# A change to a kernel

A Trainium2 kernel in raw Bass. Each change is traced through the code before it is run; then its result is given, and at the end why.

## The inputs

From the reference program:

~~~python
D_MODEL = 2048
BATCH = 1
SEQ = 128
DEPTH = 2
DEC_BATCH = 1
DEC_SEQ = 128
PAST_LEN = 128
GRID_W = 64
N_MIXERS = 2
NA_HEADS = 16
NA_HEAD_DIM = D_MODEL // NA_HEADS
NA_WIN_ROWS = 8
NA_WIN_COLS = 16
GLA_HEADS = 4
GLA_KEY_DIM = D_MODEL // 2
GLA_VAL_DIM = D_MODEL
GLA_DK = GLA_KEY_DIM // GLA_HEADS
GLA_DV = GLA_VAL_DIM // GLA_HEADS
GLA_GATE_RANK = 16
GLA_GATE_NORM = 16.0
GLA_CHUNK = 64
D_FF = 4 * D_MODEL
ROPE_THETA = 10000.0
EPS = 1e-6
ATTN_Q_BLOCK = 128
N_NA_LAYERS = (DEPTH + 1) // 2
N_GLA_LAYERS = DEPTH // 2
NEG_INF = -1e30
kernel_name = 'hybrid_natten_gla_diffusion_step'
_drawn_inputs = setup_inputs
def setup_inputs(seed: int = 0) -> dict:
    key = jax.random.key(seed)
    ks = jax.random.split(key, 24)
    nrm = lambda k, shape, s: jax.random.normal(k, shape, jnp.float32) * s
    d = D_MODEL
    return {
        'x_prompt': nrm(ks[0], (BATCH, SEQ, d), 1.0),
        'x_sample': nrm(ks[1], (DEC_BATCH, DEC_SEQ, d), 1.0),
        'cache_na_k': nrm(ks[2], (DEC_BATCH, N_NA_LAYERS, NA_HEADS, PAST_LEN, NA_HEAD_DIM), 1.0),
        'cache_na_v': nrm(ks[3], (DEC_BATCH, N_NA_LAYERS, NA_HEADS, PAST_LEN, NA_HEAD_DIM), 1.0),
        'state_gla': nrm(ks[4], (DEC_BATCH, N_GLA_LAYERS, 2, GLA_HEADS, GLA_DK, GLA_DV), 1.0),
        'c': nrm(ks[5], (DEC_BATCH, d), 1.0),
        'c_ctx': nrm(ks[6], (d,), 1.0),
        'w_ada': nrm(ks[7], (DEPTH, d, 6 * d), 0.5 * d ** -0.5),
        'b_ada': nrm(ks[8], (DEPTH, 6 * d), 0.01),
        'norm_g': 1.0 + nrm(ks[9], (DEPTH, 4, d), 0.01),
        'w_qkv_na': nrm(ks[10], (N_NA_LAYERS, d, 3 * d), d ** -0.5),
        'w_o_na': nrm(ks[11], (N_NA_LAYERS, d, d), d ** -0.5),
        'rpb_na': nrm(ks[12], (N_NA_LAYERS, NA_HEADS, 2 * NA_WIN_ROWS - 1, 2 * NA_WIN_COLS - 1), 0.1),
        'w_qkvg_gla': nrm(ks[13], (N_GLA_LAYERS, d, 2 * GLA_KEY_DIM + 2 * GLA_VAL_DIM), d ** -0.5),
        'w_a1_gla': nrm(ks[14], (N_GLA_LAYERS, 2, d, GLA_GATE_RANK), d ** -0.5),
        'w_a2_gla': nrm(ks[15], (N_GLA_LAYERS, 2, GLA_GATE_RANK, GLA_KEY_DIM), GLA_GATE_RANK ** -0.5),
        'b_a_gla': nrm(ks[16], (N_GLA_LAYERS, 2, GLA_KEY_DIM), 0.1),
        'g_head_gla': 1.0 + nrm(ks[17], (N_GLA_LAYERS, GLA_DV), 0.01),
        'w_o_gla': nrm(ks[18], (N_GLA_LAYERS, GLA_VAL_DIM, d), GLA_VAL_DIM ** -0.5),
        'w1_mlp': nrm(ks[19], (DEPTH, d, D_FF), d ** -0.5),
        'w2_mlp': nrm(ks[20], (DEPTH, D_FF, d), D_FF ** -0.5),
    }
def setup_inputs(seed=0):
    import zlib
    import numpy as np
    out = dict(_drawn_inputs(seed))
    spreads = {}
    factors = {'state_gla': 15.741,
     'norm_g': 3.66,
     'rpb_na': 4.019,
     'g_head_gla': 64.0,
     'cache_na_k': 8.0,
     'cache_na_v': 8.0}
    for name, (base, spread) in spreads.items():
        noise = np.random.default_rng([zlib.crc32(name.encode()), seed]).standard_normal(out[name].shape)
        drawn = base * np.exp(spread * noise) if base else spread * noise
        out[name] = __import__('jax').numpy.asarray(drawn.astype(out[name].dtype))
    for name, factor in factors.items():
        out[name] = (out[name] * factor).astype(out[name].dtype)
    return out
~~~

## The kernel

This version passes the check below. Parts that the changes do not touch are left out, as marked.

~~~python
import concourse.bass as bass
from concourse import mybir
from contextlib import ExitStack
import numpy as np
P = 128
D = 2048
KC = D // P
TOK = 128
T2 = 2 * TOK
FF = 4 * D
HID_GROUPS = FF // D
ADA = 6 * D
UNIT_ROWS = 1024
UKC = UNIT_ROWS // P
UC = 256
# ... lines 16 to 23 left out
DK = 256
DV = 512
KEY = GLA_H * DK
CHUNK = 64
# ... lines 28 to 33 left out
ADA_BLOCKS = ADA // P
# ... lines 35 to 47 left out
    after = [s > t, s < t]
# ... lines 49 to 58 left out
def build_program(nc, x_prompt, x_sample, cache_na_k, cache_na_v, state_gla, c, c_ctx, w_ada, b_ada, norm_g,
# ... lines 60 to 70 left out
    with ctx:
# ... lines 72 to 89 left out
        CB = sb("CB", [P, 2048])
# ... lines 91 to 99 left out
        WINM = sb("WINM", [P, P])
# ... lines 101 to 108 left out
        YN = D // YC
# ... lines 110 to 128 left out
        FG = FC // P
# ... lines 130 to 139 left out
        M_MLP0 = M_WO0 + D // UC
        MLP_SLABS = 2 * HID_GROUPS * D // UC
        M_QKV1 = M_MLP0 + MLP_SLABS
# ... lines 143 to 145 left out
        NB = D // UC // 2
        A_QKV0 = 2 * D // UC
        QU = 4
        NA_UNITS = M_WO0 - M_REST
# ... lines 150 to 158 stand in the diff
        QV = FROM0 + QUADS0
        QS = QV + 1
        FROM1 = QS + 1
        A_QKV1 = A_MLP0 + HID_GROUPS * PU + 1
        A_WO1 = A_QKV1
        A_MLP1 = A_WO1 + 3
        A_END = 2 * ADA // UC
        BETWEEN = {0: A_MLP0 - 1, 1: A_QKV1 - 1, 2: A_MLP1 - 1}
        QUAD_UNITS = [A_WO0] + [A_MLP0 + SKIP0 + GU * g + PU for g in range(QUADS0)]
        QUAD_UNITS += [A_WO1 + SKIP, A_WO1 + SKIP + QU, A_MLP1 + SKIP_V, A_END - QU]
        assert A_MLP1 + SKIP_V + 2 * QU - 1 == A_END
# ... lines 170 to 189 left out
        mod_done = sem("mod_done")
        square_done = sem("square_done")
        hid_hi = sem("hid_hi")
        hid_done = sem("hid_done")
        h_ready = sem("h_ready")
        squared, crossed = sem("squared"), sem("crossed")
# ... lines 196 to 201 stand in the diff
        sumsq = sem("sumsq")
        std_ready = sem("std_ready")
        x_ready = sem("x_ready")
        xn_ready = sem("xn_ready")
# ... lines 206 to 210 left out
        ROWS_TB = psum[5]
# ... lines 212 to 217 left out
        GAIN_ROW = WINM[0:2 * KC, :]
# ... lines 219 to 222 left out
        gain_rows = nc.dram_tensor("gain_rows", [4, 2, D], f32, kind="Internal").ap()
        EVAC_INCS = (2, 2, 3, 1)
        gain_ready, gain_turned, gain_row = sem("gain_ready"), sem("gain_turned"), sem("gain_row")
        gain_stored, gain_in, y_gained = sem("gain_stored"), [sem(f"gain_in{n}") for n in range(YN)], sem("y_gained")
        diag_ready = sem("diag_ready")
# ... lines 228 to 234 stand in the diff
        FLUSHES = [(A_QKV0, 32, A_WO0, 0), (32, 40, 40 - SKIP0, FROM0), (40, 64, 64 - SKIP0 - 2 * QU, FROM0 + 2),
                   (64, 80, A_WO1, QS), (80, 88, 88 - SKIP_V, FROM1), (88, A_END, A_MLP1, FROM1 + QUADS1)]
        FLUSH_AT = {(0, 0): 0, (0, 3): 1, (1, 0): 2, (2, 0): 3, (2, 3): 4, (3, 0): 5}
        ROWS = CB[:, 512:1024]
        ROWSUM_T = CB[:, 1024:1024 + P]
        QROW, QROW_V = CB[:, 1152:1152 + UC], CB[:, 1792:1792 + UC]
        PICKS, PICKS_V = CB[:, 1408:1472], SCR[:, 2 * S4 + 3840:2 * S4 + 3904]
        QUADS_VB, QUADS_SB = psum[7], psum[4]
        XF = X[:, :, :].rearrange("p b n -> p (b n)")
        QN = QU * UC
        QACC = [XF[:, D + QN * b:D + QN * b + QN] for b in range(2)]
        QTILE = [XF[:, QN * q:QN * q + QN] for q in range(2)]
        x_park = nc.dram_tensor("x_park", [P, 2, D], f32, kind="Internal").ap()
        quad_in = [sem(f"quad_in{q}") for q in range(2)]
        quad_step, quad_summed = sem("quad_step"), sem("quad_summed")
# ... lines 250 to 255 stand in the diff
        x_parked, x_back, pick_ready = [sem("x_parked0"), sem("x_parked1")], sem("x_back"), sem("pick_ready")
        NORM_OF = ((0, 0, 1, 2), (1, 0, 3, 5), (2, 1, 1, 2), (3, 1, 3, 5))
        def rows_stored(a):
            return a * 32 - A_QKV0 * 32
# ... lines 260 to 263 left out
        def output_base(m):
            return m + 4 * NB * (HID_GROUPS - 1) + 2 * NB
        def evacuated(m0, n, b):
            return m0 * 2 + (4 + 2 * sum(EVAC_INCS[:n]) + EVAC_INCS[n] * (b + 1))
# ... lines 268 to 309 left out
        def attention_tensor(pe, unit, feature_body, token_body, ada_rows):
# ... lines 311 to 355 left out
            def between(r):
                h, before = HEAD_AT.get(r), PROBS_AT.get(r)
                def point(q):
                    if q == 0 and before is not None:
                        turn_probs(before)
                    if q == 1:
                        if h is not None:
# ... lines 363 to 368 left out
                    if q == 2:
                        if h is not None:
                            cache_scores(h)
                        if before is not None:
# ... lines 373 to 394 left out
        def attention_scalar(act, split_hi, ada_row, store_row):
# ... lines 396 to 424 left out
            for r in range(SLABS):
                m, s = M_REST + r + 1, (M_REST + r + 1) % 2
                h, before = HEAD_AT.get(r), PROBS_AT.get(r)
                if before is not None:
                    turned_probs(before)
                heads = (TAIL, TAIL + 1) if r == LAST else () if h is None else (h,)
# ... lines 431 to 441 left out
                if before is not None and before % 4 == 3:
# ... lines 443 to 447 left out
        def attention_vector(dve, split_lo, evacuate, halves, quad_tile):
# ... lines 449 to 470 left out
            def evacuate_slab(r):
# ... lines 472 to 474 left out
                elif kind == "K":
                    how = lambda bank, b: halves(KR[j % 2][:, b, :], bank[:, :])
                else:
                    how = lambda bank, b: halves(OQ[:, 2 * j + b, :], bank[:, :])
                evacuate(M_REST + r, (M_REST + r) % 2, how)
            for r in range(SLABS):
                m, s = M_REST + r + 1, (M_REST + r + 1) % 2
                h, before = HEAD_AT.get(r), PROBS_AT.get(r)
                if r:
                    evacuate_slab(r - 1)
                    done = PROBS_AT.get(r - 1)
                    if done is not None and done % 4 == 3:
                        o_lo(done // 4)
                if 1 <= r <= KC:
                    quad_tile(0, r - 1, QUAD_SLOT[r - 1], (r - 1) // 2)
                split_lo(m, s, (0,))
                heads = (TAIL, TAIL + 1) if r == LAST else () if h is None else (h,)
                for x in heads:
                    maxima(x)
                if before is not None:
# ... lines 495 to 566 left out
        R_QK, R_ITEM, R_G = D // UC, D // UC + 2, 2 * D // UC
# ... lines 568 to 574 left out
        def gate_evacuated(g):
            if g >= GATES_WIDE:
                return slab_evacuated(R_G + g)
            return 4 + 2 * (M_QKV1 + R_G) + 2 * sum(GATE_INCS[:g // 2 + 1])
# ... lines 579 to 590 left out
        def gla_tensor(pe, unit, wide_unit, body, quad_rows):
# ... lines 592 to 604 left out
            def turns(n):
# ... lines 606 to 608 left out
                else:
                    pe.wait_ge(mod_done, 3)
# ... lines 611 to 633 left out
            def inner(n):
# ... lines 635 to 637 left out
                for d in range(2):
                    for j in range(2):
                        at = DK * d + P * j
                        mm(ATT_B[:, P * d:P * d + P], KDEC[:, at:at + P], QDEC[:, at:at + P], start=(j == 0),
                           stop=(j == 1))
                for d in range(2):
                    keys = slice(CHUNK * d, CHUNK * d + CHUNK)
                    q = CHUNK * (1 - d)
                    for j in range(2):
                        at = DK * d + P * j + q
                        end = mm(ATT_B[keys, P * d + q:P * d + q + CHUNK], KENDF[:, d, j, :], QDEC[:, at:at + CHUNK],
                                 start=(j == 0), stop=(j == 1))
                end.then_inc(sem("gla_att"), 1)
            def final_state(i, x):
# ... lines 652 to 654 left out
                elif i:
                    pe.wait_ge(gla_saved, 2 * i)
                else:
                    pe.wait_ge(quad_row, QV + 2)
# ... lines 659 to 674 left out
            def turn_out(h):
# ... lines 676 to 678 left out
                else:
                    pe.wait_ge(gla_saved, ITEMS)
                    pe.wait_ge(quad_row, QS + 2)
                for k in range(4 * h, 4 * h + 4):
                    bank = OUT_TB[2 * (h % 2) + (k % 4) // 2]
                    for s in range(2):
                        at = T2 * (k % 2) + TOK * s
                        end = turn(bank[:, at:at + TOK], VG[:, s, P * k:P * k + P], IDENT)
                end.then_inc(sem("gla_out_turned"), 1)
            def between(r):
                n = r - R_ITEM
                i, t = n // 2, n % 2
                def point(p):
                    if n == -1 and p == 1:
                        gates(0)
                    if n == -1 and p == 3:
                        quad_rows(QV, 3, QUADS_VB, PICKS_V)
                    if n == ITEMS and p == 1:
                        outer(n - 1)
                    if n == ITEMS and p == 2:
                        pe.wait_ge(sem("gla_exps"), ITEMS)
                        quad_rows(QS, 3, QUADS_SB, PICKS_V)
# ... lines 701 to 710 left out
                    if p == 1:
                        if t:
                            final_state(i, 2)
                        elif n:
# ... lines 715 to 727 left out
            for i in range(GLA_H):
                first = R_QK + 2 * i
                pe.wait_ge(bank_free, evacuated(M_QKV1 + R_QK, i - 2, 1) if i > 1 else (M_QKV1 + R_QK) * 2 + 2)
                points = [between(first), between(first + 1)]
# ... lines 732 to 735 left out
            for i in range(len(GATE_INCS)):
                first = R_G + 2 * i
                pe.wait_ge(bank_free, (M_QKV1 + R_G) * 2 + 2 + 2 * i)
                points = [between(first), between(first + 1)]
# ... lines 740 to 746 left out
        def gla_scalar(act, split_hi, quad_store):
# ... lines 748 to 791 left out
            for r in range(R_QK, 3 * D // UC):
# ... lines 793 to 797 left out
                if n == 0:
                    quad_store(QV, QUAD_UNITS[QV], QUADS_VB, QROW_V)
                if 0 <= n < ITEMS:
# ... lines 801 to 804 left out
                    elif n:
# ... lines 806 to 813 left out
                if n == ITEMS:
# ... lines 815 to 817 left out
                    quad_store(QS, QUAD_UNITS[QS], QUADS_SB, QROW_V)
# ... lines 819 to 828 left out
        def gla_vector(dve, link, split_lo, evacuate, value_tile, scan_tile):
# ... lines 830 to 835 left out
            def gate(n):
# ... lines 837 to 839 left out
                for d in range(2):
                    at = CHUNK - 1 + d
                    end = nc.vector.tensor_copy(
                        decay[:, d, :, 1 - d],
                        QDEC[:, DK * d:DK * d + DK].rearrange("p (j t) -> p j t", j=2)[:, :, at])
# ... lines 845 to 964 left out
        def gla_pool(pool, value_quad, quad_load, return_x):
            tt = nc.gpsimd.tensor_tensor
            linked = [0]
            def link(ins):
                linked[0] += 1
                ins.then_inc(sem("pool_own"), 1)
                pool.wait_ge(sem("pool_own"), linked[0])
            pool.wait_ge(hid_done, HID_GROUPS * KC + 2)
            pool.dma_start(CB[:, 0:768], t_gla).then_inc(sem("gla_in"), 16)
            link(nc.gpsimd.memset(CB[0:64, 768:768 + KEY], 0.0))
            for d in range(2):
                pool.dma_start(W2A[32 * d:32 * d + RANK, :], w_a2_gla[0, d]).then_inc(sem("gla_in"), 16)
                pool.dma_start(W2A[32 * d + RANK:32 * d + RANK + 1, :], b_a_gla[0, d:d + 1]).then_inc(
                    sem("gla_in"), 16)
            pool.wait_ge(x_ready, 16)
# ... lines 980 to 995 left out
            def rotate(i):
                pool.wait_ge(bank_free, slab_evacuated(R_QK + 2 * i + 1))
                for x in range(2):
                    pairs = QKB[i % 2][:, x, 1, :].rearrange("p (h x n) -> p h x n", h=2, x=2)
                    x1, x2 = pairs[:, :, 0, :], pairs[:, :, 1, :]
                    tt(ROT[0], x2, SIN, ALU.mult)
                    link(tt(ROT[1], x1, SIN, ALU.mult))
                    tt(x1, x1, COS, ALU.mult)
                    link(tt(x2, x2, COS, ALU.mult))
                    tt(x1, x1, ROT[0], ALU.subtract)
                    link(tt(x2, x2, ROT[1], ALU.add))
# ... lines 1007 to 1030 left out
        def _(sp):
# ... lines 1032 to 1039 left out
            def load_ada(a, layer, col, halves=range(2)):
                for u in halves:
                    sp.wait_ge(ada0_used if u == 0 else ada_done, a + 1)
                    src = w_ada[layer, u * UNIT_ROWS:(u + 1) * UNIT_ROWS, ds(col, UC)] \
                        .rearrange("(c p) n -> p c n", p=P)
                    sp.dma_start(ADW[:, u, :].rearrange("p (c n) -> p c n", c=UKC), src).then_inc(ada_in[u], 16)
            def stream(m, bodies, w, row, ada, a=0, layer=0, a_first=0):
                with sp.Fori(0, bodies) as i:
                    for s in range(2):
                        load_slab(i * 2 + (m + s), w, row, i * (2 * UC) + s * UC)
                        if s < ada:
                            load_ada(i * ada + (a + s), layer, i * (ada * UC) + (a + s - a_first) * UC)
# ... lines 1052 to 1105 left out
            load_ada(A_QKV0, 0, A_QKV0 * UC)
            for r in range(1, SLABS):
                load_slab(M_REST + r, wq0, 0, na_column(*ORDER[r]), 2 if r == 1 else 1)
                load_ada(A_QKV0 + r, 0, (A_QKV0 + r) * UC)
            def plan_ada(plan, first, layer, skip):
                def ada(halves):
                    if plan:
                        load_ada(first + plan[0], layer, (first + plan[0] + skip) * UC - layer * ADA, halves)
# ... lines 1114 to 1126 stand in the diff
                        if s == 1:
                            unit_ada(i, 0)
                for n in range(YN):
# ... lines 1130 to 1136 stand in the diff
                mlp_group(g, 0, M_MLP0, A_MLP0, 1)
            mlp_group(HID_GROUPS - 1, 0, M_MLP0, A_MLP0, 1, True)
            wq1 = w_qkvg_gla[0]
            for n in range(YN):
# ... lines 1141 to 1153 left out
            with sp.Fori(len(GATE_INCS), NB) as i:
# ... lines 1155 to 1159 left out
            with sp.Fori(0, HID_GROUPS) as g:
                mlp_group(g, 1, M_MLP1, None, 1)
# ... lines 1162 to 1167 left out
        def _(pe):
# ... lines 1169 to 1174 left out
            def unit(m, s, u, passes, quarter=None, between=None):
# ... lines 1176 to 1180 left out
                if quarter:
                    for part in range(2):
                        quarter(2 * u + part)
                        for number, body in enumerate(passes):
                            if part == 0 and number and number == low_from:
                                pe.wait_ge(lo_done, m * 2 + u + 3)
                            for b in range(2):
# ... lines 1188 to 1194 left out
                                elif number == low_from and part and b:
                                    end.then_inc(unit0_used, 1)
                    return
                for b in range(2):
# ... lines 1199 to 1201 left out
                    for number, body in enumerate(passes):
                        if b == 0 and number and number == low_from:
                            pe.wait_ge(lo_done, m * 2 + u + 3)
                        for k in range(UKC):
                            first, last = u == 0 and k == 0, u == 1 and k == UKC - 1
                            end = body(bank, hi, lo, b, UKC * u + k, k, first, last)
                    if u == 1:
                        end.then_inc(block_done, 1)
                    elif b == 1:
# ... lines 1211 to 1213 left out
            def features_out(act):
                def high(bank, hi, lo, b, kc, k, first, last):
                    return mm(bank[:, 0:2 * T2], hi[:, k, P * b:P * b + P], act[:, kc, 0:2 * T2], start=first, stop=False)
                def low(bank, hi, lo, b, kc, k, first, last):
                    return mm(bank[:, 0:T2], lo[:, k, P * b:P * b + P], act[:, kc, 0:T2], start=False, stop=last)
                return high, low
            def tokens_out(act):
                def body(bank, hi, lo, b, kc, k, first, last):
                    xh = act[:, kc, TOK * b:TOK * b + TOK]
                    xl = act[:, kc, T2 + TOK * b:T2 + TOK * b + TOK]
                    mm(bank[:, 0:UC], xh, hi[:, k, :], start=first, stop=False)
# ... lines 1225 to 1240 left out
            def quad_rows(q, times, bank=ROWS_TB, picks=PICKS):
                pe.wait_ge(quad_step, q * KC + (KC + 1))
                pe.wait_ge(quad_row, q + 1)
                pe.wait_ge(pick_ready, 2 * times)
                for b in range(2):
                    for j in range(QU):
                        end = mm(bank[32 * j:32 * j + 32, 0:UC], picks[:, 32 * b:32 * b + 32], QACC[b][:, UC * j:UC * j + UC],
                                 start=(b == 0), stop=(b == 1))
                end.then_inc(quad_summed, 1)
# ... lines 1250 to 1253 left out
            def step(m, s, body, ada=None, filled=None, banks_read=None):
                for u in range(2):
                    unit(m, s, u, body, filled)
                    if ada is not None and u == 0:
# ... lines 1258 to 1260 left out
            def stream(m, bodies, body, ada, a=0, filled=None, start=0, banks_read=None):
                with pe.Fori(start, bodies) as i:
# ... lines 1263 to 1282 left out
            def out_unit(m0, n, x, act, banks=YB, after=None):
                pe.wait_ge(lo_done, m0 * 2 + (4 * n + x + 3))
                for b in range(2):
# ... lines 1286 to 1288 left out
                    elif b:
# ... lines 1290 to 1297 left out
            def out_slab(m0, n, act, waits, between, f=None, banks=YB):
                pe.wait_ge(bank_free, evacuated(m0, n - 2, 1) if n > 1 else m0 * 2 + 2)
                if f is not None and n == YN - 1:
                    last_slab(m0, act, waits, between, f)
                    return
                for x in range(4):
                    waits(x)
                    out_unit(m0, n, x, act, banks)
                    if f is not None and n == 1 and x == 0:
                        turn_gain(m0, f)
                    between(n, x)
                    if f is not None and n == 0 and x == 2:
# ... lines 1310 to 1329 left out
            def planned_ada(first, plan):
                def between(n, x):
                    if first is not None and x == 2 and plan[n]:
                        ada_rows(first + plan[n][0])
# ... lines 1334 to 1380 left out
            def first_select(t):
# ... lines 1382 to 1384 left out
                at = 2 * FG * (t % 2)
                for b in range(FG):
                    end = mm(FIRST_SELB[:, at + 2 * b:at + 2 * b + 2], FIRST_ROW[t % 2][:, P * b:P * b + P], SEL,
                             start=True, stop=True)
                end.then_inc(first_sel, 1)
            def first_unit(q):
# ... lines 1391 to 1394 left out
                for b in range(2):
                    bank = psum[2 * v + b][:, :]
                    for k in range(FG):
                        kc = FG * j + k
                        xh, xl = (HM[:, kc, at:at + TOK] for at in (TOK * b, T2 + TOK * b))
# ... lines 1400 to 1424 left out
            def na_between(n, x):
# ... lines 1426 to 1428 left out
                if n == 0 and x == 1:
                    pe.wait_ge(bank_free, M_WO0 * 2 + 4)
                    quad_rows(0, 1, QUAD0_BANK)
# ... lines 1432 to 1434 left out
            def mlp(layer, m, a, f, first, groups, quads=None):
                with pe.Fori(first, groups) as g:
                    mlp_group(g, layer, m, a, f, None, quads)
            def mlp_group(g, layer, m, a, f, norm=None, quads=None):
                with pe.Fori(0, NB) as i:
                    for s in range(2):
                        slab = g * (4 * NB) + i * 2 + (m + s)
                        ada = g * PU + i + a if s == 1 and a is not None else None
# ... lines 1443 to 1456 stand in the diff
                    modulated(2)()
                planned_ada(A_QKV1, PLAN_V)(n, x)
                if n == 0 and x == 2:
                    gla_low_rank_tensor(pe)
            for n in range(YN):
                out_slab(M_QKV1, n, FULL(HM), filled(3), value_ada, None, WIDE)
            turn_out = gla_tensor(pe, unit, out_unit, tokens_out(HM), quad_rows)
# ... lines 1464 to 1474 left out
            mlp(1, M_MLP1, None, 5, 0, QUADS1, FROM1)
            mlp(1, M_MLP1, None, 5, QUADS1, HID_GROUPS - 1)
            mlp_group(HID_GROUPS - 1, 1, M_MLP1, None, 5, 3)
        @block.scalar
        def _(act):
# ... lines 1480 to 1501 left out
            def ada_row(a, first=False, bank=ROWB):
                act.wait_ge(ada_done, a + 2)
                if not first:
# ... lines 1505 to 1511 left out
            def quad_store(q, unit, bank=ROWS_TB, row=QROW):
                act.wait_ge(quad_summed, q + 2)
                act.wait_ge(quad_out, q * (16 * QU) + 16)
                actv(row, bank[:, 0:UC], ACT.Copy).then_inc(quad_row, 1)
                act.wait_ge(quad_row, q + 2)
                for j in range(QU):
                    act.dma_start(mod_rows[ds(unit + j, 1)].rearrange("o h b j n -> (o b j) h n"),
                                  row[32 * j:32 * j + 8, :].rearrange("p (h n) -> p h n", h=2)).then_inc(quad_out, 16)
            def fetch_rows(i):
                first, end, stored, quads = FLUSHES[i]
                act.wait_ge(row_out, rows_stored(stored))
                if quads:
                    act.wait_ge(quad_out, quads * (16 * QU) + 16)
                if i:
                    act.wait_ge(rows_summed, i)
                act.dma_start(ROWS[0:4 * (end - first), :],
                              mod_rows[first:end].rearrange("a h b j n -> (a h b) (j n)")).then_inc(rows_in, 16)
# ... lines 1529 to 1533 left out
            def step(m, s, ada=None, hidden=None, prefetch=True):
                if prefetch:
                    split_hi(m + 1, 1 - s)
                if ada is not None:
                    ada_row(ada[0])
                if hidden is not None:
                    round_hidden(*hidden)
                if ada is not None:
                    store_row(*ada)
            def square(x, f, n, b):
                at = SQUARED[x, f, n, b]
                row = {"x": XX, "y": YY, "g": GG2}[x]
                junk = JUNK if f < 0 else YJUNK[f]
                if at > 2:
                    act.wait_ge(squared, at - 2)
# ... lines 1549 to 1552 left out
                elif x == "y":
# ... lines 1554 to 1557 left out
                actv(junk[:, at % 2, :], src, ACT.Square, accum_out=ACC[:, row, b, n:n + 1]).then_inc(squared, 1)
# ... lines 1559 to 1562 left out
            def more_squares(f, parts):
                if f is not None and f < 3:
                    for x, n in parts:
                        for b in range(2):
                            square(x, f, int(n), b)
# ... lines 1568 to 1572 left out
            def out_slab(m0, n, ada=(), f=None, last=False, keys=0, early=False):
                m = m0 + 2 * n
                if n == 0 and f is not None:
# ... lines 1576 to 1578 left out
                    fetch_rows(FLUSH_AT[f, n])
                if f is not None and n:
                    out_squares(m0, f, n - 1)
                for a, at in ada if early else ():
                    ada_row(a)
# ... lines 1584 to 1589 stand in the diff
                if not last:
                    split_hi(m + 2, 0, range(2), keys)
# ... lines 1592 to 1599 stand in the diff
                        square("x", -1, n, b)
                norm_std(0, STD, SUMS[:, XX, :])
            def norm_std(r, std, sums):
                act.wait_ge(sumsq, r + 1)
                actv(std, sums, ACT.Sqrt, bias=EPSC[:, :], scale=1.0 / D).then_inc(std_ready, 1)
# ... lines 1605 to 1608 left out
            def modulate(f, shift, g):
                act.wait_ge(prompt_turned, 4 * f + g + 1)
                bank = PROMPT_TB[g % 2]
                for k in range(4 * g, 4 * g + 4):
                    at = P * (k % 4)
                    end = actv(SQ[:, k, 0:TOK], bank[:, at:at + P], ACT.Identity, bias=MODT[:, shift + k, 0:1],
                               scale=GAIN[:, k, 0:1])
                end.then_inc(mod_x, 1)
            def finish_stage(m0, f, layer=0, j=0):
# ... lines 1618 to 1628 left out
                if f < 3:
                    ada_row(BETWEEN[f], False, BETWEEN_ROWB)
                    modulate(f + 1, shift, 2)
                    store_row(BETWEEN[f], BETWEEN[f] + (SKIP0, SKIP, SKIP_V)[f])
# ... lines 1633 to 1662 left out
            act.sem_inc(quad_row, 1)
            act.sem_inc(quad_out, 16)
# ... lines 1665 to 1693 left out
            for n in range(YN):
                out_slab(M_WO0, n, tuple((A_WO0 + at, A_WO0 + SKIP0 + at) for at in PLAN_WO0[n]), 0)
            finish_stage(M_WO0, 0, 0, 3)
            def mlp(layer, m, a, quads, units):
# ... lines 1698 to 1704 stand in the diff
                    for s in range(2):
                        slab = g * (4 * NB) + i * 2 + (m + s)
                        ada = (g * PU + i + a, g * GU + i + (a + SKIP0)) if s == 1 and a is not None else None
                        step(slab, s, ada, (g * KC + i * 4 + (layer * HID_GROUPS * KC + 2 * s), i, s))
                if quad is not None:
                    quad_store(*quad)
                m0 = g * (4 * NB) + (m + 2 * NB)
                f = 2 * layer + 1 if complete else None
                for n in range(YN):
                    out_slab(m0, n, out_units(g, n, a), f, last and n == YN - 1)
                if complete:
                    finish_stage(m0, f, 1, 0)
            mlp(0, M_MLP0, A_MLP0, FROM0, GU)
            for n in range(YN):
                out_slab(M_QKV1, n, tuple((A_QKV1 + at, A_QKV1 + SKIP + at) for at in PLAN_V[n]), None, False, 1 if n == YN - 1 else 0)
            gla_scalar(act, split_hi, quad_store)
            for n in range(YN):
                out_slab(M_WO1, n, tuple((A_WO1 + at, A_WO1 + SKIP_V + at) for at in PLAN_WO[n]), 2, early=n == 0)
            finish_stage(M_WO1, 2, 1, 3)
            mlp(1, M_MLP1, None, FROM1, QU - 1)
        @block.vector
        def _(dve):
# ... lines 1727 to 1753 left out
            def sum_rows(i):
                rows = 4 * (FLUSHES[i][1] - FLUSHES[i][0])
                dve.wait_ge(rows_in, 16 * (i + 1))
                nc.vector.reduce_sum(ROWSUM_T[0:rows, :], ROWS[0:rows, :].rearrange("p (j n) -> p n j", j=4),
                                     AX.X).then_inc(rows_summed, 1)
            def add_biases(i):
                first, end = 2 * FLUSHES[i][0], 2 * FLUSHES[i][1]
                dve.wait_ge(rows_turned, i + 1)
                tt(MODT[:, first:end, :], ROWS_TB[:, 0:2 * (end - first)].rearrange("p (k b) -> p k b", b=2),
                   BT[:, first:end].unsqueeze(2).broadcast_to([P, end - first, 2]), ALU.add).then_inc(mod_done, 1)
                dve.wait_ge(mod_done, i + 1)
# ... lines 1765 to 1768 left out
            def halves(dst, bank):
                return nc.vector.reduce_sum(dst, bank.rearrange("p (h t) -> p t h", h=2), AX.X)
            def to_blocks(dst, first):
                return lambda i, s: lambda bank, b: halves(
                    dst[:, ds(i * 4 + (first + 2 * s + b), 1), :].rearrange("p o t -> p (o t)"), bank)
# ... lines 1774 to 1776 left out
            def store_gain(f):
                dve.wait_ge(gain_turned, f + 1)
                ts(GAIN_ROW, GAIN_TB[0:2 * KC, 0:P], 1.0, None, ALU.mult).then_inc(gain_row, 1)
# ... lines 1780 to 1785 left out
            def cross(f, n, b):
                at = 8 * f + 2 * n + b + 1
                dve.wait_ge(y_gained, at)
                dve.wait_ge(x_back, 32 + 16 * f)
                if n:
                    dve.wait_ge(crossed, at - 2)
                nc.vector.scalar_tensor_tensor(XJUNK[f][:, b, :], gained(f, b, n), 1.0, X[:, b, YC * n:YC * n + YC], ALU.mult,
                                               ALU.mult, accum_out=ACC[:, XG, b, n:n + 1]).then_inc(crossed, 1)
            def quad_tile(q, k, slot, at):
                dve.wait_ge(quad_in[slot], q * (32 * PER_SLOT[slot]) + (at * 32 + 32))
                if isinstance(k, int) and k == 0:
                    dve.wait_ge(quad_summed, q + 1)
                    for b in range(2):
                        end = ts(QACC[b], QTILE[slot], CS[:, 0, b:b + 1], None, ALU.mult)
                else:
                    dve.wait_ge(quad_step, q * KC + (k + 1))
                    for b in range(2):
# ... lines 1803 to 1811 stand in the diff
            def scan_tile(k):
                quad_tile(QS, k, QUAD_SLOT[k], QUAD_SLOT[:k].count(QUAD_SLOT[k]))
            def value_slab(n):
                m = M_QKV1 + 2 * n
# ... lines 1816 to 1820 left out
                    if k >= 0:
                        value_tile(k)
                for b in range(2):
                    evacuate_out(m, n, b, False, VG, WIDE, b + 7)
# ... lines 1825 to 1835 stand in the diff
                        for x in (range(2) if n == 2 else (2,)):
                            for b in range(2):
# ... lines 1838 to 1850 stand in the diff
                for b in range(2):
                    evacuate_out(m, n, b, add, Y, YB, b + 7)
            def evacuate_out(m, n, b, add, dst, banks, ends):
                bank, y = banks[n % 2][b][:, :], dst[:, b, YC * n:YC * n + YC]
# ... lines 1855 to 1865 left out
            def gain(layer, norm, mod, plus):
                first = ADA_BLOCKS * layer + KC * mod
                ng = NGT[:, (4 * layer + norm) * KC:(4 * layer + norm + 1) * KC]
                link(ts(GAIN[:, :, :], MODT[:, first:first + KC, :], plus, None, ALU.add))
                link(tt(GAIN[:, :, :], GAIN[:, :, :],
                        ng.unsqueeze(2).broadcast_to([P, KC, 2]), ALU.mult))
            def gain_post(f, layer, norm, mod):
                gain(layer, norm, mod, 0.0)
# ... lines 1874 to 1906 left out
            def both_norms(f, m0, add, layer, norm, mod):
                flush = FLUSH_AT.get((f, YN - 1))
                stream_norm(m0, f, 0, add)
                if flush is not None:
                    add_biases(flush)
                gain(layer, norm, mod, 1.0)
# ... lines 1913 to 1921 left out
                for g in range(4):
# ... lines 1923 to 1926 left out
                    for k in range(4 * g, 4 * g + 4):
                        at = P * (k % 4)
                        end = ts(SQ[:, k, TOK:T2], bank[:, at:at + P], GAIN[:, k, 1:2], MODT[:, shift + k, 1:2],
# ... lines 1930 to 1964 left out
            def first_modt(t):
                j, shift = t // 2, t % 2
                first = (1 - shift) * KC + FG * j
                at = 2 * FG * (t % 2)
                dve.wait_ge(first_sel, t + 1)
                tt(MODT[:, first:first + FG, :], FIRST_SELB[:, at:at + 2 * FG].rearrange("p (b s) -> p b s", b=FG),
                   BT[:, first:first + FG].unsqueeze(2).broadcast_to([P, FG, 2]), ALU.add).then_inc(first_mod, 1)
# ... lines 1972 to 2005 left out
            attention_vector(dve, split_lo, evacuate, halves, quad_tile)
# ... lines 2007 to 2010 left out
            for n in range(YN):
                out_slab(M_WO0, n, False, 0)
            both_norms(0, M_WO0, False, 0, 2, 4)
            def mlp(layer, m):
# ... lines 2015 to 2030 stand in the diff
                        hidden_body(g, i, layer, m, quad, (0, 1))
                    hidden_body(g, NB - 1, layer, m, quad, (0,))
# ... lines 2033 to 2046 stand in the diff
                        halves(RELU[:, b, :], MAIN[2 * s + b]).then_inc(bank_free, 1)
                    for b in range(2):
                        dve.wait_ge(bank_free, slab * 2 + b + 5)
                        nc.vector.scalar_tensor_tensor(RELU[:, b, :], RELU[:, b, :], 0.0, RELU[:, b, :], ALU.max,
                                                       ALU.mult).then_inc(square_done, 1)
                    for b in range(2):
                        dve.wait_ge(hid_hi, k + b + 1)
                        tt(hid[b][:, T2:2 * T2], RELU[:, b, :], hid[b][:, 0:T2].bitcast(f32),
                           ALU.subtract).then_inc(hid_done, 1)
            mlp(0, M_MLP0)
            both_norms(1, output_base(M_MLP0), True, 1, 0, 1)
# ... lines 2058 to 2065 left out
            mlp(1, M_MLP1)
# ... lines 2067 to 2073 left out
        def _(pool):
# ... lines 2075 to 2093 left out
                    pool.dma_start(BIAS[GRID_W * qr:GRID_W * qr + GRID_W, :, GRID_W * kr:GRID_W * kr + GRID_W],
                                   src).then_inc(sem("bias_in"), 16)
            pool.wait_ge(sem("bias_in"), 64)
            pool.wait_ge(sem("window_in"), 16)
            nc.gpsimd.tensor_tensor(BIAS, BIAS, WINM[:, :].unsqueeze(1).broadcast_to([P, NA_H, P]), ALU.add).then_inc(
# ... lines 2099 to 2110 stand in the diff
                    for b in range(2):
                        pool.dma_start(GAINY[f][:, b, cols], gain_rows[f, b:b + 1, cols].partition_broadcast(P)).then_inc(
                            gain_in[n], 16)
            def quad_load(q, k):
                slot, before = QUAD_SLOT[k], QUAD_BEFORE[k]
                if before is not None:
                    pool.wait_ge(quad_step, KC * q + before + 2)
                elif q:
                    pool.wait_ge(quad_step, KC * (q - 1) + KC - 2 + slot + 2)
                unit, end, edge = QUAD_UNITS[q], QUAD_UNITS[q] + QU, ADA // UC
                middle = edge if unit < edge < end else unit + QU // 2
                for first, last in ((unit, middle), (middle, end)):
                    at, col = (first - unit) * UC, first % edge * UC
                    n = (last - first) * UC
                    pool.dma_start(QTILE[slot][:, at:at + n],
                                   w_ada[first // edge, P * k:P * k + P, col:col + n]).then_inc(quad_in[slot], 16)
# ... lines 2127 to 2133 left out
            def return_x(quads):
                pool.wait_ge(quad_summed, quads + 1)
# ... lines 2136 to 2147 left out
                if b:
                    pool.wait_ge(lo_done, M_WO0 * 2 + (3 + 3))
                pool.dma_start(X[:, b, :], x[0]).then_inc(x_back, 16)
            load_gain(0)
# ... lines 2152 to 2160 stand in the diff
                    quad_load(QV, k)
            gla_pool(pool, value_quad, quad_load, return_x)
            pool.wait_ge(h_ready, 4 * 5)
            for b in range(2):
                pool.wait_ge(gla_final_out[b], 16 * 2 * GLA_H)
            load_gain(2)
            park_x(3, 6)
            for q in range(FROM1, FROM1 + QUADS1):
                for k in range(KC):
                    quad_load(q, k)
            return_x(FROM1 + QUADS1)
            load_gain(3)
# ... lines 2173 to 2196 left out
~~~

## The check

Each version is built for the chip and then run in the instruction-level simulator with its race detector on. The run must end, and the outputs must be finite and agree with the reference within bounds. A version can fail by a data race, a semaphore race, a deadlock, NaN or inf, wrong values, a read of memory that it has not written, or a refusal by the build. The simulator fills memory that was never written with NaN and refuses most reads of bytes that still belong to an earlier tile.

## Change 1, to the kernel above

~~~diff
--- before.py
+++ after.py
@@ -150,9 +150,9 @@
         A_WO0 = A_QKV0 + NA_UNITS
         SKIP0 = QU
         A_MLP0 = 5 * D // UC + 1 - SKIP0
-        PU = NB + 2
+        PU = NB + 1
         GU = PU + QU
-        QUADS0, QUADS1 = HID_GROUPS - 1, 2
+        QUADS0, QUADS1 = HID_GROUPS, 2
         SKIP = SKIP0 + QUADS0 * QU
         SKIP_V = SKIP + 2 * QU
         FROM0 = 1
@@ -196,6 +196,8 @@
         SQUARES = [("x", -1, n, b) for n in range(4) for b in range(2)]
         for f in range(4):
             parts = ("y0", "x0", "y1", "x1", "y2", "x2", "g0", "g1", "x3", "g2")
+            if f == 1:
+                parts = ("y0", "y1", "x0", "x1", "y2", "x2", "g0", "g1", "x3", "g2")
             SQUARES += [(x, f, int(n), b) for x, n in parts for b in range(2) if x == "y" or f < 3]
             SQUARES += [(x, f, 3, b) for b in range(2) for x in "yg" if x == "y" or f < 3]
         SQUARED = {key: number + 1 for number, key in enumerate(SQUARES)}
@@ -228,7 +230,7 @@
         prompt_turned, sample_turned = sem("prompt_turned"), sem("sample_turned")
         prompt_xn, sample_xn = sem("prompt_xn"), sem("sample_xn")
         PLAN_WO0, PLAN_WO, PLAN_V = ((0,), (1,), (), ()), ((0,), (1,), (), ()), ((), (), (), ())
-        PLAN_MLP = ((0,), (1,), (), ())
+        PLAN_MLP = ((0,), (), (), ())
         def out_units(g, n, a):
             return () if a is None else tuple((g * PU + (a + NB + at), g * GU + (a + SKIP0 + NB + at)) for at in PLAN_MLP[n])
         mod_rows = nc.dram_tensor("mod_rows", [2 * ADA // UC, 2, 2, 4, P], f32, kind="Internal").ap()
@@ -250,6 +252,9 @@
         quad_row, quad_out = sem("quad_row"), sem("quad_out")
         OUT_TILES = (3, 3, 3, 1)
         UP_TILES = KC - sum(OUT_TILES)
+        LAST_TILES = (4, 3, 0, 0)
+        LAST_UP = KC - sum(LAST_TILES)
+        assert LAST_UP == 2 * NB + 1
         QUAD_SLOT = [k % 2 for k in range(KC)]
         QUAD_BEFORE = [max((p for p in range(k) if QUAD_SLOT[p] == QUAD_SLOT[k]), default=None) for k in range(KC)]
         PER_SLOT = [QUAD_SLOT.count(s) for s in range(2)]
@@ -1114,13 +1119,13 @@
                 return ada
             def with_between(plan, n):
                 at = YN - 1 if plan[YN - 2] else YN - 2
-                return plan[n] + ((max(map(max, filter(None, plan))) + 1,) if n == at else ())
+                return plan[n] + ((sum(map(len, plan)),) if n == at else ())
             for n in range(YN):
                 load_out(M_WO0, n, w_o_na[0], 0, plan_ada(with_between(PLAN_WO0, n), A_WO0, 0, SKIP0))
             def mlp_group(g, layer, m, a, at, more=False):
-                def unit_ada(i, x, halves=range(2)):
+                def unit_ada(i, x, halves=range(2), skip=SKIP0):
                     if a is not None:
-                        load_ada(g * PU + i + (a + x), at, g * (GU * UC) + i * UC + ((a + x + SKIP0) * UC - at * ADA), halves)
+                        load_ada(g * PU + i + (a + x), at, g * (GU * UC) + i * UC + ((a + x + skip) * UC - at * ADA), halves)
                 with sp.Fori(0, NB) as i:
                     for s in range(2):
                         load_slab(g * (4 * NB) + i * 2 + (m + s), w1_mlp[layer], 0, g * D + i * (2 * UC) + s * UC)
@@ -1130,7 +1135,7 @@
                     plan = with_between(PLAN_MLP, n) if more else PLAN_MLP[n]
                     def ada(halves):
                         if plan:
-                            unit_ada(0, NB + plan[0], halves)
+                            unit_ada(0, NB + plan[0], halves, SKIP0 if NB + plan[0] < PU else SKIP0 + QU)
                     load_out(g * (4 * NB) + (m + 2 * NB), n, w2_mlp[layer], g * D, ada)
             mlp_group(0, 0, M_MLP0, A_MLP0, 0)
             with sp.Fori(1, HID_GROUPS - 1) as g:
@@ -1443,14 +1448,18 @@
                         step(slab, s, features_out(HM), ada, filled(f), modulated(2 * layer + 1))
                 def between(n, x):
                     planned_ada(None if a is None else g * PU + (a + NB), PLAN_MLP)(n, x)
-                    if quads is not None and n == YN - 1 and x == 3:
+                    if quads is not None and norm is None and n == YN - 1 and x == 3:
+                        quad_rows(g + quads, 2 * layer + 2)
+                    if quads is not None and norm is not None and n == 1 and x == 3:
+                        pe.wait_ge(mod_done, 3)
                         quad_rows(g + quads, 2 * layer + 2)
                 for n in range(YN):
                     out_slab(g * (4 * NB) + (m + 2 * NB), n, FULL(HID),
                              lambda x: pe.wait_ge(hid_done, g * KC + (layer * HID_GROUPS * KC + 4 * (x + 1) + 2)),
                              between, norm)
-            mlp(0, M_MLP0, A_MLP0, 2, 0, QUADS0, FROM0)
-            mlp_group(HID_GROUPS - 1, 0, M_MLP0, A_MLP0, 2, 1)
+            mlp(0, M_MLP0, A_MLP0, 2, 0, HID_GROUPS - 1, FROM0)
+            mlp_group(HID_GROUPS - 1, 0, M_MLP0, A_MLP0, 2, 1, FROM0)
+            pe.wait_ge(quad_row, QV + 1)
             turn_rest(2, output_base(M_MLP0))
             def value_ada(n, x):
                 if n == 0 and x == 0:
@@ -1584,6 +1593,8 @@
                     store_row(a, at)
                 if n == 0 and f == 0:
                     quad_store(0, QUAD_UNITS[0], QUAD0_BANK)
+                if n == YN - 2 and f == 1:
+                    quad_store(QV - 1, QUAD_UNITS[QV - 1])
                 if f is not None and n == YN - 1:
                     more_squares(f, ("x2", "g0", "g1", "x3", "g2"))
                     return
@@ -1592,8 +1603,10 @@
                 for a, at in () if early else ada:
                     ada_row(a)
                     store_row(a, at)
-                if 0 < n < YN - 1:
+                if 0 < n < YN - 1 and f != 1:
                     more_squares(f, (("x0",), ("x1",))[n - 1])
+                if n == YN - 2 and f == 1:
+                    more_squares(f, ("x0", "x1"))
             def start_squares():
                 for n in range(YN):
                     for b in range(2):
@@ -1698,7 +1711,7 @@
                 mlp_group(0, layer, m, a)
                 with act.Fori(1, HID_GROUPS - 1) as g:
                     mlp_group(g, layer, m, a, (g + (quads - 1), g * units + (QUAD_UNITS[quads] - units)))
-                mlp_group(HID_GROUPS - 1, layer, m, a, (QV - 1, QUAD_UNITS[QV - 1]) if layer == 0 else None, True,
+                mlp_group(HID_GROUPS - 1, layer, m, a, (QV - 2, QUAD_UNITS[QV - 2]) if layer == 0 else None, True,
                           layer == 1)
             def mlp_group(g, layer, m, a, quad=None, complete=False, last=False):
                 with act.Fori(0, NB) as i:
@@ -1803,9 +1816,11 @@
                         scale = CS[:, ds(k, 1), b:b + 1].rearrange("p o n -> p (o n)")
                         end = nc.vector.scalar_tensor_tensor(QACC[b], QTILE[slot], scale, QACC[b], ALU.mult, ALU.add)
                 end.then_inc(quad_step, 1)
+            def out_tiles(q):
+                return LAST_TILES if isinstance(q, int) and q == QV - 1 else OUT_TILES
             def quad_out_tile(q, n, x):
                 if q is not None:
-                    k = UP_TILES + sum(OUT_TILES[:n]) + x
+                    k = KC - sum(out_tiles(q)[n:]) + x
                     quad_tile(q, k, QUAD_SLOT[k], QUAD_SLOT[:k].count(QUAD_SLOT[k]))
             def value_tile(k):
                 quad_tile(QV, k, QUAD_SLOT[k], QUAD_SLOT[:k].count(QUAD_SLOT[k]))
@@ -1825,11 +1840,12 @@
             def out_slab(m0, n, add, f=None, last=False, quad=None):
                 m = m0 + 2 * n
                 split_lo(m + 1, 1)
-                quad_out_tile(quad, n, 0)
+                if quad is not None and out_tiles(quad)[n]:
+                    quad_out_tile(quad, n, 0)
                 flush = FLUSH_AT.get((f, n))
                 if n == 1 and f is not None:
                     store_gain(f)
-                if flush is not None:
+                if flush is not None and n < YN - 1:
                     sum_rows(flush)
                 if f is not None:
                     if n >= 2:
@@ -1838,13 +1854,16 @@
                                 gain_y(f, x, b)
                     if n == 3 and f < 3:
                         for x in range(3):
+                            if x == 1 and flush is not None:
+                                sum_rows(flush)
                             for b in range(2):
                                 cross(f, x, b)
                     if n == YN - 1:
                         return
                 split_lo(m + 2, 0)
-                for x in range(1, OUT_TILES[n]):
-                    quad_out_tile(quad, n, x)
+                if quad is not None:
+                    for x in range(1, out_tiles(quad)[n]):
+                        quad_out_tile(quad, n, x)
                 if flush is not None:
                     add_biases(flush)
                     gain_post(*NORM_OF[f])
@@ -2015,16 +2034,21 @@
                 quads, first = ((QUADS0, FROM0), (QUADS1, FROM1))[layer]
                 dve.wait_ge(x_parked[1], 16 * (2 * layer + 1))
                 mlp_group(0, layer, m, False, first, False)
-                with dve.Fori(1, quads) as g:
+                with dve.Fori(1, min(quads, HID_GROUPS - 1)) as g:
                     mlp_group(g, layer, m, False, g + first)
                 if quads < HID_GROUPS - 1:
                     with dve.Fori(quads, HID_GROUPS - 1) as g:
                         mlp_group(g, layer, m)
-                mlp_group(HID_GROUPS - 1, layer, m, True)
+                mlp_group(HID_GROUPS - 1, layer, m, True, HID_GROUPS - 1 + first if quads == HID_GROUPS else None)
             def mlp_group(g, layer, m, complete=False, quad=None, add=True):
                 if quad is None:
                     with dve.Fori(0, NB) as i:
                         hidden_body(g, i, layer, m)
+                elif complete:
+                    hidden_body(g, 0, layer, m, quad, (0, 1), 1)
+                    with dve.Fori(1, NB) as i:
+                        hidden_body(g, i, layer, m, quad, (0, 1), 1)
+                    quad_tile(quad, LAST_UP - 1, (LAST_UP - 1) % 2, NB)
                 else:
                     hidden_body(g, 0, layer, m, quad, (1,))
                     with dve.Fori(1, NB - 1) as i:
@@ -2033,14 +2057,14 @@
                 for n in range(YN):
                     out_slab(g * (4 * NB) + (m + 2 * NB), n, add, 2 * layer + 1 if complete else None,
                              complete and layer and n == YN - 1, quad=quad)
-            def hidden_body(g, i, layer, m, quad=None, tiles=()):
+            def hidden_body(g, i, layer, m, quad=None, tiles=(), ahead=0):
                 for s in range(2):
                     slab = g * (4 * NB) + i * 2 + (m + s)
                     k = g * KC + i * 4 + (layer * HID_GROUPS * KC + 2 * s)
                     hid = [HID[:, ds(i * 4 + (2 * s + b), 1), :].rearrange("p o t -> p (o t)") for b in range(2)]
                     split_lo(slab + 1, 1 - s)
                     if s in tiles:
-                        quad_tile(quad, i * 2 + (s - 1), 1 - s, i + (s - 1))
+                        quad_tile(quad, i * 2 + (s - 1 + ahead), (1 + s + ahead) % 2, i + ((s + 1 + ahead) // 2 - 1))
                     for b in range(2):
                         dve.wait_ge(hid_done, k + b + 1)
                         dve.wait_ge(block_done, slab * 2 + b + 5)
@@ -2099,12 +2123,13 @@
                 sem("bias_ready"), 1)
             pool.wait_ge(sem("bias_ready"), 1)
             pool.dma_start(FLIP, t_window[:, P:2 * P]).then_inc(sem("flip_in"), 16)
-            def load_gain(f):
-                pool.wait_ge(gain_row, f + 1)
-                pool.dma_start(gain_rows[f].rearrange("b (k n) -> k b n", k=KC), GAIN_ROW).then_inc(gain_stored, 16)
-                pool.wait_ge(gain_stored, 16 * (f + 1))
+            def load_gain(f, parts=range(YN)):
+                if 0 in parts:
+                    pool.wait_ge(gain_row, f + 1)
+                    pool.dma_start(gain_rows[f].rearrange("b (k n) -> k b n", k=KC), GAIN_ROW).then_inc(gain_stored, 16)
+                    pool.wait_ge(gain_stored, 16 * (f + 1))
                 m0 = (M_WO0, output_base(M_MLP0), M_WO1, output_base(M_MLP1))[f]
-                for n in range(YN):
+                for n in parts:
                     if n >= 2:
                         pool.wait_ge(lo_done, m0 * 2 + (2 * 4 + 2 * (n - 2) + 1 + 3))
                     cols = slice(YC * n, YC * n + YC)
@@ -2152,9 +2177,11 @@
             park_x(1, 3)
             for q in range(FROM0, QV):
                 for k in range(KC):
+                    if q == QV - 1 and k == KC - 1:
+                        load_gain(1, (0, 1))
                     quad_load(q, k)
             return_x(QV)
-            load_gain(1)
+            load_gain(1, (2, 3))
             def value_quad():
                 park_x(2, 4, PICKS_V)
                 for k in range(KC):
~~~

### Trace

1. The diff in order.
- PU 6→5, QUADS0 3→4. These move GU, SKIP, SKIP_V, QV, QS, FROM1, A_QKV1 and every ada column.
- SQUARES order for f=1.
- PLAN_MLP drops the unit in slab 1.
- New LAST_TILES and LAST_UP.
- SP: `with_between` uses a sum of lengths, and `unit_ada` gains a skip.
- PE: quad rows for the last layer-0 group at n=1, x=3, into ROWS_TB (psum[5]), plus a `quad_row` wait afterwards.
- ACT: quad_store(QV-1) at n=2 of f=1, the x squares moved, and group 3 stores QV-2.
- DVE: `out_tiles`, `sum_rows` moved behind the first cross at n=3, a complete branch with a quad, and `ahead`.
- Pool: load_gain split in two, its first half before the last quad_load of quad QV-1.

2. Columns. NB=4, HID_GROUPS=4, A_MLP0=37, GU=9, SKIP=20, SKIP_V=28, A_QKV1=A_WO1=58, A_MLP1=61. The assert gives 61+28+7=96=A_END.
- Group 0 covers 41..45 and quad 1 covers 46..49.
- Group 1 covers 50..54 and quad 2 covers 55..58.
- Group 2 covers 59..63 and quad 3 covers 64..67.
- Group 3 covers 68..72 and quad 4 covers 73..76.
- The between unit is 57+20=77. QV=5 covers 78..81 and QS=6 covers 82..85. A_WO1 gives 86 and 87, between gives 88, then 89..95.

There is no hole. Quad 1 crosses edge 48, and `middle = edge` splits it 2+2, each DMA adding 16, so quad_in still rises by 32.

3. Does SP load the right between unit? In PLAN_MLP the sum of lengths is 1, so n=2 loads x=NB+1=5. Since 5 is not below PU, skip is 8. For g=3 this gives a=15+42=57 and column 27+50=77, equal to BETWEEN[1]=57 plus SKIP. PLAN_WO0 gives 2, as its max+1 did.

4. Flushes. Flush 2 (columns 40..63) waits for units below 52, whose last column is 63, and for quads 0..2 at quad_out 208. Quad 3 starts at 64 and is outside. Flush 3 waits for A_WO1=58 and six quads, covering 64..79. Flush 4 waits for 60 units and seven quads, covering up to 87. All match.

5. DVE tiles of quad 4. With ahead=1, i=0 gives k=0 slot 0 at=0 and k=1 slot 1 at=0. i=3 gives k=6 and 7, at=3. Then `quad_tile(quad, 8, 0, 4)` follows. In n=0, k=16-7+x gives 9..12; in n=1, k=13..15; n=2 and n=3 have none. With ahead=0, slot and count reduce to 1-s and i+s-1, the old values. k=0 waits quad_summed≥5, which PE reaches at the end of group 2 without needing group 3. Ends at quad_step 1+80=81, what quad_rows(4) awaits.

6. Does the early load_gain deadlock? Tile 15 is loaded only after gain_row≥2. DVE runs tile 13, then `store_gain(f)`, then tiles 14 and 15. Load 14 is issued before load_gain. PE turns the gain after unit x=0 of n=1, whose low half was split in n=0. No cycle.

7. PE bank ROWS_TB. quad_rows(4) waits mod_done 3, so add_biases(2) has read the bank. It waits quad_row 5, so quad 3 has been copied out. After the group `pe.wait_ge(quad_row, QV + 1)` waits 6, reached by quad 4's copy, before turn_rest. If GAIN_TB shared this bank, its DVE read is behind gain_row, which tile 15's load needed. The left-out `last_slab` body cannot be judged.

8. ACT squares. For f=1: n=1 does y0; n=2 does y1, x0, x1; n=3 does y2 and then x2 g0 g1 x3 g2. That is the new order. Group 1 stores quad 1 (unit 46), group 2 quad 2 (55), group 3 quad 3 (64), and n=2 quad 4 (73). return_x(5) needs quad_summed 6, reached by PE at n=1, so x squares at n=2 are not behind a later event.

9. `sum_rows` at n=3 applies to f=0 and f=2. The first cross needs y_gained from slab 2 and x_back, neither of which follows the row sum. It closes.

10. QROW now has a later user. QROW is CB[:, 1152:1408]. ACT at n=2 runs `actv(row, bank[:, 0:UC], ACT.Copy)` into it, then issues four DMAs that read partitions 0..7, 32..39, 64..71 and 96..103. What else writes there? gla_pool issues `nc.gpsimd.memset(CB[0:64, 768:768 + KEY], 0.0)` with KEY=1024, so columns 768..1791 of partitions 0..63. That contains QROW for j=0 and j=1, and also PICKS at 1408..1471.

11. What orders the memset after the store? Pool first runs return_x(5), waiting quad_summed 6. That follows PE's sum, so the PICKS read is safe, but ACT's copy comes after that increment. load_gain(1,(2,3)) then waits lo_done m0*2+12 and m0*2+14. The second is the low split of slab m0+5, the first thing DVE does in n=2. Its printed place precedes ACT's store and does not follow it. Then `pool.wait_ge(hid_done, HID_GROUPS * KC + 2)` is 66, met once layer 0's hidden blocks are done. x_ready is awaited only after the memset.

12. Before the change, quad 3 was the last user of QROW before the memset. ACT stored it before fetch_rows(2), and fetch → rows_in → DVE → gain_row → Pool put at least ACT's copy before the memset. Its DMA reads had only queue position, which the Trainium skill's DMA page says is not completion order; a wait on quad_out may sit in the left-out body of return_x. Such a wait, keyed on its argument, would also cover quad 4. In the printed lines there is none, and the old chain through gain_row now precedes the store.

13. Weighing. Columns, tile counts, squares order, psum[5] and the gain split all close. The open place is CB[0:64, 1152:1408]: Pool's memset against ACT's late copy and its outgoing DMAs, with no printed semaphore between them. The forecast is a data race there, tempered by the unprinted rest of return_x. If that body waits on quad_out, the version should pass.

Verdict before the run: it fails with a data race (chance of passing: 47 in 100).

### Result

The version failed with a data race.

~~~text
RaceCondition: Single-core race (core 0)
WRITE(CB) without proper synchronization with prior op READ(CB) that updates quad_out to 288, but this WRITE only waited on quad_out >= 208. The prior op is SDMA packets on HWDGE queue of Activation (qActDynamicHW) engines 0,1,2,3,4,5,6,7 (#101 on engine 0).
Prior Instruction I-12312 : ACT DMACopy wait:S[quad_row]>=6 out=[dt.float32@mod_rows_set+149504:[[128, 8], [1024, 2], [1, 128]]] in=[dt.float32@CB_set+1152:[[2048, 8], [128, 2], [1, 128]]] queue=qActDynamicHW mode=Copy oob_is_err=True cce_op=AluOpType.bypass single_packet=False ant_dge_precooked=True  update:S[quad_out]+=16
Current Instruction I-18902 :  PL Memset out=[dt.float32@CB_set+768:[[2048, 64], [1, 1024]]] mode=Const constant=0  update:S[pool_own]++1
~~~

## Trying a fix

Steps 10 and 11 found this: the READ(CB) raising `quad_out` to 288 is quad 4's first store from QROW, and Pool's memset had waited only for 208. Pool needs the full count, `QV * (16 * QU) + 16` = 336, right before that memset, its first write there.

~~~diff
--- before.py
+++ after.py
@@ -977,4 +977,5 @@
             pool.wait_ge(hid_done, HID_GROUPS * KC + 2)
             pool.dma_start(CB[:, 0:768], t_gla).then_inc(sem("gla_in"), 16)
+            pool.wait_ge(quad_out, QV * (16 * QU) + 16)
             link(nc.gpsimd.memset(CB[0:64, 768:768 + KEY], 0.0))
             for d in range(2):
~~~

At 336 all four stores of quad 4 have finished, and each followed ACT's copy into QROW, so both accesses precede the memset. ACT's next `quad_store` itself waits for 336 before adding, so the new wait should not be a semaphore race. Pool has already issued `return_x(QV)` and both halves of `load_gain` when it stops, so a deadlock is unlikely. The main risk is a second race in the early gain load or another left-out buffer. Chance of passing: 77 in 100.

The patched version passed the check.

The run confirms that the wait for 336 removes the reported race and that it ends without a deadlock; the patched version was not run on a chip. The patch cures the fault and keeps the whole change. It gives up the overlap of the memset, and of Pool's later work, with quad 4's stores. The wait could also stand right after `load_gain(1, (2, 3))`.

## Why change 1 failed

The deciding rule is from the Trainium skill's DMA page: the ordering that a kernel author has for a DMA is a wait on its full completion count.

The old kernel stored quad 3, its last from `QROW` before the memset, ahead of `fetch_rows(2)` on the same ACT queue. The fetch's completion likely covered those reads: per that page, a later descriptor's completion on one queue of one engine means earlier reads are finished. Change 1 stores quad 4 at `n == YN - 2`, behind that fetch, so neither the fetch nor the chain through `gain_row` orders these reads before the memset.

A chip could store zeros in `mod_rows`; the failing version was not run on one.

The trace in hindsight. The trace's forecast was right. Steps 10 and 11 decided it. Step 12 is false in "Its DMA reads had only queue position, which the Trainium skill's DMA page says is not completion order": for reads on one engine and queue, the page guarantees that earlier ones are finished when a later descriptor completes. Its doubt about the unprinted `return_x` is settled: nothing there waited for quad 4's DMAs, since the memset was covered only to 208. Step 1 is too wide in "every ada column": the columns before 46, group 0's 41 to 45 among them, keep their units. The message names the DMA read, not ACT's copy into QROW, so that second pair rests on the code. Step 7's remark on `last_slab` rested on left-out lines; the patched version passed with it unchanged.

To carry over. When a change moves or adds a store behind the event that ordered the later writers of its staging buffer, list those writers, here Pool's memset over `QROW` among them, and check that each is ordered after the store's reads: for example by the store's full completion count, or by the completion of a later DMA whose packets follow on every ring that the store used.
